# Two-layer trunk: convolution, grouped-query attention with RoPE, routed top-two experts

A Trainium2 kernel in raw Bass, and a series of changes to it. Each change is traced through the code, then its result is given.

The kernel runs a convolution block, a first layer of sixteen routed experts, attention and a second expert layer over 512 tokens held as four tiles of 128 in `x_sb`. Each engine has its own hand-written queue: sync streams weights into the six slots of `wring`, PE multiplies into the eight banks of `ps`, VectorE and ScalarE empty those banks, and GpSimd scatters token numbers and gathers rows. Experts alternate between two sets of buffers in `arena`, and tokens beyond one block of 64 go through `extras`. The attention phase is cut into named units that take banks 5 to 7 in turn, by a list `order` that all engines share. Dependences between engines are semaphore counts that are written out by hand.

## The inputs

The reference program's inputs, by name, type and shape:

~~~text
x: float32 [1, 512, 1024]
positions: int32 [1, 512]
conv_w1: float32 [1, 1024, 2048]
conv_b1: float32 [1, 2048]
conv_dw: float32 [1, 31, 1024]
conv_dwb: float32 [1, 1024]
conv_ln_g: float32 [1, 1024]
conv_ln_b: float32 [1, 1024]
conv_w2: float32 [1, 1024, 1024]
conv_b2: float32 [1, 1024]
kv_w: float32 [1024, 512]
kv_b: float32 [512]
attn_wq: float32 [1, 1024, 1024]
attn_bq: float32 [1, 1024]
attn_sinks: float32 [1, 16]
attn_wo: float32 [1, 1024, 1024]
attn_bo: float32 [1, 1024]
router_w: float32 [1024, 16]
router_b: float32 [16]
moe_w_gate: float32 [2, 16, 1024, 512]
moe_w_up: float32 [2, 16, 1024, 512]
moe_w_down: float32 [2, 16, 512, 1024]
ln_g: float32 [2, 2, 1024]
ln_b: float32 [2, 2, 1024]
~~~

## The kernel

This version passes the check below. Parts that the changes do not touch are left out, as marked.

~~~python
import math
from contextlib import ExitStack
import concourse.bass as bass
from concourse import mybir
F32 = mybir.dt.float32
BF16 = mybir.dt.bfloat16
I32 = mybir.dt.int32
U32 = mybir.dt.uint32
ALU = mybir.AluOpType
ACT = mybir.ActivationFunctionType
AX = mybir.AxisListType
P = 128
D = 1024
S = 512
T = S // P
KD = D // P
CW = 31
HD = 64
HH = HD // 2
NQ = D // HD
NKV = 4
GQ = NQ // NKV
KVD = NKV * HD
E = 16
NG = 4
EPG = E // NG
F = D // 2
DEPTH = 2
CAP = 64
NBLK = S // CAP
TBLK = 2 * E
assert 2 * S // CAP <= E
DVE_TILES = 6
ALPHA = (2.0 * DEPTH) ** 0.25
EPS = 1e-5
NEG = -1e30
THETA = 10000.0
NLN = 5 * T
PB1, PDWB, PGAM, PBET, NPRM = 0, 16, 24, 32, 40
TWO_PI = 2.0 * math.pi
# ... lines 41 to 47 left out
MAGIC = 1.5 * 2 ** 23
def trunk(nc, x_in, positions, conv_w1, conv_b1, conv_dw, conv_dwb, conv_ln_g, conv_ln_b,
# ... lines 50 to 53 left out
    x_dram = nc.dram_tensor("x_dram", [S, D], F32).ap()
    tok_dram = nc.dram_tensor("tok_dram", [E * S, 1], U32).ap()
    y_dram = nc.dram_tensor("y_dram", [TBLK * CAP, D], F32).ap()
    xd_rows = x_dram.rearrange("(t p) d -> p t d", p=P)
    with ExitStack() as ctx:
        def sb(name, shape, dt=F32):
            return ctx.enter_context(nc.sbuf_tensor(name, shape, dt))
        def sem(name):
            return ctx.enter_context(nc.semaphore(name))
# ... lines 63 to 123 left out
        kvrow = rows[:, 2 * D:2 * D + 2 * KVD]
        def view(at, *shape):
            n = math.prod(shape)
            v = arena[:, at:at + n]
            if len(shape) == 2:
                v = v.rearrange("p (a b) -> p a b", a=shape[0])
            if len(shape) == 3:
                v = v.rearrange("p (a b c) -> p a b c", a=shape[0], b=shape[1])
            return v
        PADW = S + CW - 1
# ... lines 134 to 139 left out
        AT = 4096 + KD * PADW + KD * S
# ... lines 141 to 153 left out
        PT = view(10240, KD, P)
        oT = [view(11264 + i * D, KD, P) for i in range(2)]
        xg = [view(i * D, D) for i in range(3)]
        xgT = [view(3072 + i * S, KD, CAP) for i in range(3)]
        sg = [view(4608 + i * 256, 256) for i in range(3)]
        hh = [view(5376 + i * 256, 256) for i in range(3)]
        hT = [view(6144 + i * 256, 2, P) for i in range(3)]
        ysb = [view(6912 + i * S, S) for i in range(3)]
        yg = [[view(at + j * D, D) for j in range(2)] for at in (8448, 8448 + 2 * D, 0, 2 * D)]
        rows_t = view(8448, T, E)
        rows_j = view(8448 + T * E, 2 * T, E)
        cmp7 = view(8448 + 3 * T * E, E, NBLK - 1)
        extras_before = view(8448 + 5 * T * E, E, E)
        ps = ctx.enter_context(nc.psum_tensor("ps", [P, 8, 512], F32))
        s_x = [sem(f"s_x{t}") for t in range(T)]
        s_small = sem("s_small")
# ... lines 170 to 215 left out
        s_tokf = sem("s_tokf")
        s_tokt = sem("s_tokt")
        s_tokT = sem("s_tokT")
        s_wg = [sem(f"s_wg{i}") for i in range(2)]
        s_wu = [sem(f"s_wu{i}") for i in range(2)]
        s_wd = [sem(f"s_wd{i}") for i in range(2)]
        s_idx = sem("s_idx")
        s_xg = [sem(f"s_xg{i}") for i in range(2)]
        s_xt = sem("s_xt")
        s_xgT = sem("s_xgT")
        s_gate = sem("s_gate")
        s_gud = sem("s_gud")
        s_sg = sem("s_sg")
# ... lines 229 to 242 left out
        s_oh = sem("s_oh")
        s_oht = sem("s_oht")
        s_ohTc = sem("s_ohTc")
        s_od = sem("s_od")
        s_oyc = sem("s_oyc")
        s_oy = sem("s_oy")
        s_yg = [sem(f"s_yg{t}") for t in range(T)]
        s_xal = sem("s_xal")
        s_y0g = sem("s_y0g")
        s_cmb = sem("s_cmb")
        s_rope = sem("s_rope")
        s_sin = sem("s_sin")
        s_ropeT = sem("s_ropeT")
        s_wkv = sem("s_wkv")
        s_wq = [sem(f"s_wq{i}") for i in range(2)]
# ... lines 258 to 280 left out
        wq_src = attn_wq[0].rearrange("(p k) n -> p k n", k=KD)
        wo_src = attn_wo[0].rearrange("(k p) n -> p k n", p=P)
        gate_src = moe_w_gate.rearrange("l e (p k) f -> p (l e) (k f)", k=KD)
        up_src = moe_w_up.rearrange("l e (p k) f -> p (l e) (k f)", k=KD)
        down_src = moe_w_down.rearrange("l e (j p) n -> p (l e) j n", p=P)
        def fillers(t):
            plan = [("Xa Xb", "KV R"), ("Q0", "W0"), ("Q1", "KT"), ("QTa W1", "QTb Da Db E")]
            lag = {"X": 1, "K": 1, "Q": 1, "W": -1, "D": -2, "E": -2, "R": -3}
            units = [[[(u, t + lag[u[0]]) for u in part.split()] for part in pair] for pair in plan]
            return [tuple([(u, n) for u, n in part if 0 <= n < T] for part in pair) for pair in units]
        first_units = [(u, 0) for u in "Xa Xb KV Q0 Q1 KT QTa QTb".split()]
        last_units = [("R", T - 3), ("Da", T - 2), ("Db", T - 2), ("E", T - 2), ("W0", T - 1), ("W1", T - 1),
                      ("R", T - 2), ("Da", T - 1), ("Db", T - 1), ("E", T - 1), ("R", T - 1)]
        order = first_units + [u for t in range(T) for pair in fillers(t) for part in pair for u in part] + last_units
        place = {u: (5 + i % 3, i // 3 + 1) for i, u in enumerate(order)}
        def free(pe, u):
            bank, n = place[u]
            if n > 1:
                pe.wait_ge(bank_read[bank - 5], n - 1)
        def full(eng, u):
            bank, n = place[u]
            eng.wait_ge(bank_full[bank - 5], n)
            return bank
        def taken(eng, u):
            bank, n = place[u]
            eng.wait_ge(bank_read[bank - 5], n)
        glu_order = [0, 1, 2, 3, 4, 6, 5, 7]
        def glu_count(c):
            return glu_order.index(c) + 1
        def diag(c):
            return wring[:, 2 + c - DVE_TILES, 0:CW * P].rearrange("p (k n) -> p k n", k=CW)
        def slot(i, *dims):
            v = wring[:, i, :]
            if len(dims) == 1:
                return v.rearrange("p (k n) -> p k n", k=dims[0])
            return v.rearrange("p (k h n) -> p k h n", k=dims[0], h=dims[1])
        def in_register(eng, reg, value):
            if isinstance(value, int):
                return value
            eng.reg_mov(reg, value)
            return eng.snap(reg, min_val=0, max_val=1 << 16)
        @block.sync
        def _(sp):
            for t in range(T):
                sp.dma_start(x_sb[:, t, :], x_rows[:, t, :]).then_inc(s_x[t], 16)
            for i in range(4):
                for h in range(2):
                    sp.dma_start(slot(i, KD, 2)[:, :, h, :],
                                 w1_src[:, :, h, 256 * i:256 * i + 256]).then_inc(s_w1[i], 16)
            for i in range(2):
                sp.dma_start(slot(4 + i, 4), w2_src[:, 4 * i:4 * i + 4, :]).then_inc(s_w2[i], 16)
            def gate(l, e, b):
                sp.dma_start(wring[:, 3 * b, :], gate_src[:, bass.ds(E * l + e, 1), :]).then_inc(s_wg[b], 16)
            def up(l, e, b):
                sp.dma_start(wring[:, 3 * b + 1, :], up_src[:, bass.ds(E * l + e, 1), :]).then_inc(s_wu[b], 16)
            def down(l, e, b):
                sp.dma_start(slot(3 * b + 2, 4), down_src[:, bass.ds(E * l + e, 1), :, :]).then_inc(s_wd[b], 16)
            def experts_from_2(l):
                with sp.Fori(0, (E - 2) // 2) as i:
                    for b in range(2):
                        e = 2 * i + 2 + b
                        sp.wait_ge(s_gud, e + (E * l - 1))
                        gate(l, e, b)
                        up(l, e, b)
                        sp.wait_ge(s_dn, e + (E * l - 1))
                        down(l, e, b)
            sp.wait_ge(s_g1, 2)
            gate(0, 0, 0)
            sp.wait_ge(s_g1, 4)
            up(0, 0, 0)
            sp.wait_ge(s_pec, 1)
            down(0, 0, 0)
            sp.wait_ge(s_pec, 2)
            gate(0, 1, 1)
            sp.wait_ge(s_C, T)
            up(0, 1, 1)
            down(0, 1, 1)
            experts_from_2(0)
            sp.wait_ge(s_gud, E - 1)
            sp.dma_start(slot(0, KD), kv_src).then_inc(s_wkv, 16)
            for t in range(T):
                sp.wait_ge(s_yg[t], 32)
            sp.dma_start(slot(1, KD), wq_src[:, :, 0:512]).then_inc(s_wq[0], 16)
            sp.wait_ge(s_dn, E - 1)
            sp.dma_start(slot(2, KD), wq_src[:, :, 512:1024]).then_inc(s_wq[1], 16)
            sp.wait_ge(s_gud, E)
            sp.dma_start(slot(3, KD), wo_src[:, :, 0:512]).then_inc(s_wo[0], 16)
            sp.dma_start(slot(4, KD), wo_src[:, :, 512:1024]).then_inc(s_wo[1], 16)
            sp.wait_ge(s_dn, E)
            down(1, 1, 1)
            full(sp, ("KV", T - 1))
            gate(1, 0, 0)
            full(sp, ("Q1", T - 1))
            up(1, 0, 0)
            down(1, 0, 0)
            full(sp, ("W1", T - 1))
            gate(1, 1, 1)
            up(1, 1, 1)
            experts_from_2(1)
        @block.tensor
        def _(pe):
            g = ctx.enter_context(pe.register("pe_extra"))
            r_pe = [ctx.enter_context(pe.register(f"pe_r{i}")) for i in range(2)]
            pe.reg_mov(g, 1)
            def transposes(bank, src, signal, count=KD, step=KD):
                for j in range(count):
                    last = pe.transpose(ps[:, bank + j // 4, (j % 4) * P:(j % 4) * P + P],
                                        src(j), ident[:, :])
                last.then_inc(signal, 1)
# ... lines 390 to 424 left out
            def stage_a(t):
                if t >= 1:
                    pe.wait_ge(s_nt, t)
                transposes(0, lambda c: cv[:, c, t * P:(t + 1) * P], s_At)
            def stage_b(t):
                pe.wait_ge(s_nt, t + 1)
                if t >= 1:
                    pe.wait_ge(s_hc, t)
                transposes(2, lambda c: ntok[t % 2][:, c * P:(c + 1) * P], s_Bt)
# ... lines 434 to 444 left out
                                         start=(c == 0), stop=(c == KD - 1))
                last.then_inc(s_C, 1)
            def stage_d(t):
                pe.wait_ge(s_ln, t + 1)
                if t >= 1:
                    pe.wait_ge(s_aff, t)
                    pe.wait_ge(s_rankc, min(t, T - 2))
                transposes(6, lambda j: x_sb[:, t, j::KD], s_Dt)
                pe.wait_ge(s_xTt, t + 1)
                for k in range(KD):
                    last = pe.matmul(ps[:, 6, 0:E], xTt[:, k, :], rw[:, k, :], start=(k == 0), stop=(k == KD - 1))
                last.then_inc(s_lg, 1)
            def rank_products(l, t, bank):
# ... lines 458 to 466 left out
            def stage_r(t):
                if t >= 1:
                    pe.wait_ge(s_rankc, t)
                rank_products(0, t, 7).then_inc(s_rank, 1)
            pe.wait_ge(s_pecv, KD - DVE_TILES)
# ... lines 472 to 488 left out
            def token_table(l):
                pe.wait_ge(s_tokf, l + 1)
                pe.transpose(ps[0:CAP, 1, 0:E * NBLK], tok_f[:, :], ident[:, :]).then_inc(s_tokt, 1)
            def gathered_T(src, signal):
                for j in range(KD):
                    last = pe.transpose(ps[:, 0, j * CAP:(j + 1) * CAP], src[0:CAP, j::KD], ident[0:CAP, 0:CAP])
                last.then_inc(signal, 1)
            def half_products(bank, act, w, signal, first=None):
                for k in range(KD):
                    for h in range(2):
                        mm = pe.matmul(ps[h * CAP:(h + 1) * CAP, bank, 0:256], act[:, k, :],
                                       w[:, k, h * 256:(h + 1) * 256], start=(k == 0), stop=(k == KD - 1))
                        if first is not None and k == 0 and h == 0:
                            mm.then_inc(first, 1)
                mm.then_inc(signal, 1)
            def down_products(bank, act, w, signal):
                for j in range(4):
                    for h in range(2):
                        mm = pe.matmul(ps[h * CAP:(h + 1) * CAP, bank, :],
                                       act[:, j % 2, (j // 2) * CAP:(j // 2 + 1) * CAP],
                                       w[:, j, h * 512:(h + 1) * 512], start=(j == 0), stop=(j == 3))
                mm.then_inc(signal, 1)
            def experts(l):
                M0 = E * l
                W0 = 8 * l
                def stage_t(e, eh, b):
                    gathered = in_register(pe, r_pe[0], 16 * (eh + (W0 + 1)))
                    copied = in_register(pe, r_pe[1], e + M0)
                    pe.wait_ge(s_pool0, 1)
                    pe.wait_ge(s_xg[b], gathered)
                    if not (l == 0 and isinstance(e, int) and e == 0):
                        pe.wait_ge(s_xgT, copied)
                    gathered_T(xg[b], s_xt)
                def stage_g(e, eh, b, first):
                    pe.wait_ge(s_wg[b], 16 * (eh + (W0 + 1)))
                    pe.wait_ge(s_xgT, e + (M0 + 1))
                    if first or l > 0:
                        pe.wait_ge(s_sg, e + M0)
                    half_products(1, xgT[b], slot(3 * b, KD), s_gate, s_gud if first else None)
                def stage_u(e, eh, b, later):
                    pe.wait_ge(s_wu[b], 16 * (eh + (W0 + 1)))
                    if later or l > 0:
                        pe.wait_ge(s_h, e + M0)
                    half_products(2, xgT[b], slot(3 * b + 1, KD), s_up)
                def stage_h(e, b, later=True, last=False):
                    pe.wait_ge(s_h, e + (M0 + 1))
                    if later or l > 0:
                        pe.wait_ge(s_hTc, e + M0)
                    for c in range(2):
                        tr = pe.transpose(ps[:, 3, c * P:(c + 1) * P], hh[b][:, c * P:(c + 1) * P], ident[:, :])
                        if last and c == 0:
                            tr.then_inc(s_gud, 1)
                    tr.then_inc(s_ht, 1)
                def stage_y(e, eh, b, later=True):
                    pe.wait_ge(s_wd[b], 16 * (eh + (W0 + 1)))
                    pe.wait_ge(s_hTc, e + (M0 + 1))
                    if later or l > 0:
                        pe.wait_ge(s_yc, e + M0)
                    down_products(4, hT[b], slot(3 * b + 2, 4), s_dn)
                def extras(e, b, ahead):
                    n = pe.value_load(extra[0:1, l, bass.ds(e, 1)], min_val=0, max_val=NBLK - 1)
                    with pe.If(n > 0):
                        with pe.Fori(0, n):
                            now = pe.snap(g, min_val=1, max_val=4096)
                            gathered = in_register(pe, r_pe[0], now * 16)
                            copied = in_register(pe, r_pe[1], e + (M0 + ahead))
                            pe.wait_ge(s_pool0, 1)
                            pe.wait_ge(s_oxg, gathered)
                            pe.wait_ge(s_xgT, copied)
                            gathered_T(xg[2], s_oxt)
                            pe.wait_ge(s_oxgT, now)
                            half_products(5, xgT[2], slot(3 * b, KD), s_ogate)
                            half_products(6, xgT[2], slot(3 * b + 1, KD), s_oup)
                            pe.wait_ge(s_oh, now)
                            for c in range(2):
                                tr = pe.transpose(ps[:, 3, c * P:(c + 1) * P], hh[2][:, c * P:(c + 1) * P],
                                                  ident[:, :])
                            tr.then_inc(s_oht, 1)
                            pe.wait_ge(s_ohTc, now)
                            pe.wait_ge(s_wd[b], 16 * (e_half(e, b) + (W0 + 1)))
                            pe.wait_ge(s_oyc, now)
                            down_products(7, hT[2], slot(3 * b + 2, 4), s_od)
                            pe.reg_add(g, g, 1)
                def e_half(e, b):
                    return halves[b]
                pe.wait_ge(s_extra, l + 1)
                halves = [0, 0]
                stage_t(0, 0, 0)
                stage_g(0, 0, 0, False)
                stage_u(0, 0, 0, False)
                stage_t(1, 0, 1)
                extras(0, 0, 2)
                def step(e, eh, b, first_h=False, last=False):
                    halves[b] = eh
                    stage_g(e, eh, b, True)
                    stage_h(e - 1, 1 - b, later=not first_h)
                    stage_u(e, eh, b, True)
                    if not last:
                        stage_t(e + 1, eh + b, 1 - b)
                    stage_y(e - 1, eh if b else eh - 1, 1 - b, later=not first_h)
                    extras(e, b, 1 if last else 2)
                step(1, 0, 1, first_h=True)
                with pe.Fori(0, (E - 4) // 2) as i:
                    step(2 * i + 2, i + 1, 0)
                    step(2 * i + 3, i + 1, 1)
                step(E - 2, E // 2 - 1, 0)
                step(E - 1, E // 2 - 1, 1, last=True)
                stage_h(E - 1, 1, last=True)
                stage_y(E - 1, E // 2 - 1, 1)
            token_table(0)
            experts(0)
            def unit(u):
# ... lines 601 to 603 left out
                if kind in ("Xa", "Da"):
                    pe.wait_ge(s_ln, (T if kind == "Xa" else 2 * T) + t + 1)
                if kind in ("Xa", "Xb", "Da", "Db"):
                    j0 = 0 if kind[1] == "a" else 4
# ... lines 608 to 704 left out
        def _(dve):
# ... lines 706 to 708 left out
            def own(ins):
                done[0] += 1
                ins.then_inc(s_dc, 1)
                dve.wait_ge(s_dc, done[0])
# ... lines 713 to 769 left out
            def norm_x(t, n, l, which):
                xt = x_sb[:, t, :]
                moments(lambda h: x_sb[:, t, h * 512:(h + 1) * 512], n, s_mv)
                dve.wait_ge(s_mv, n + 1)
                own(dve.scalar_tensor_tensor(out=xt, in0=xt, scalar=mv[:, n, 0:1], in1=lnrow[:, which, 0, :],
                                             op0=ALU.subtract, op1=ALU.mult))
                dve.wait_ge(s_rs, n + 1)
                dve.scalar_tensor_tensor(out=xt, in0=xt, scalar=rstd[:, n:n + 1], in1=lnrow[:, which, 1, :],
                                         op0=ALU.mult, op1=ALU.add).then_inc(s_ln, 1)
# ... lines 779 to 838 left out
            def table(l):
# ... lines 840 to 861 left out
                own(dve.tensor_reduce(rowf[:, :, :].rearrange("p j t -> p (j t)"), rows_j[:, :, :], AX.X, ALU.add))
                dve.tensor_copy(rowi[:, :, :], rowf[:, :, :]).then_inc(s_rowi, 1)
                own(dve.reciprocal(gsum[:, :], gsum[:, :]))
                dve.tensor_tensor(gate_w[:, :, :], gatev[:, :, :], gsum[:, :].unsqueeze(1).to_broadcast([P, 2, T]),
# ... lines 866 to 893 left out
            def experts(l):
                M0 = E * l
                def copy_t(e, b, later):
                    dve.wait_ge(s_xt, e + (M0 + 1))
                    if later or l > 0:
                        dve.wait_ge(s_up, e + (M0 - 1))
                    dve.tensor_copy(xgT[b].rearrange("p a b -> p (a b)"), ps[:, 0, :]).then_inc(s_xgT, 1)
                def gated(e, b, later):
                    dve.wait_ge(s_up, e + (M0 + 1))
                    dve.wait_ge(s_sg, e + (M0 + 1))
                    if later or l > 0:
                        dve.wait_ge(s_ht, e + (M0 - 1))
                    dve.tensor_tensor(hh[b], sg[b], ps[:, 2, 0:256], ALU.mult).then_inc(s_h, 1)
                def copy_h(e, b, later):
                    dve.wait_ge(s_ht, e + (M0 + 1))
                    if later or l > 0:
                        dve.wait_ge(s_dn, e + (M0 - 1))
                    dve.tensor_copy(hT[b].rearrange("p a b -> p (a b)"), ps[:, 3, 0:256]).then_inc(s_hTc, 1)
                def extras(e):
                    k = dve.value_load(extra[0:1, l, bass.ds(e, 1)], min_val=0, max_val=NBLK - 1)
                    with dve.If(k > 0):
                        with dve.Fori(0, k):
                            now = dve.snap(g, min_val=1, max_val=4096)
                            dve.wait_ge(s_oxt, now + 1)
                            dve.tensor_copy(xgT[2].rearrange("p a b -> p (a b)"), ps[:, 0, :]).then_inc(s_oxgT, 1)
                            dve.wait_ge(s_oup, now)
                            dve.wait_ge(s_osg, now)
                            dve.tensor_tensor(hh[2], sg[2], ps[:, 6, 0:256], ALU.mult).then_inc(s_oh, 1)
                            dve.wait_ge(s_oht, now)
                            dve.tensor_copy(hT[2].rearrange("p a b -> p (a b)"), ps[:, 3, 0:256]).then_inc(s_ohTc, 1)
                            dve.reg_add(g, g, 1)
                dve.wait_ge(s_extra, l + 1)
                copy_t(0, 0, False)
                gated(0, 0, False)
                copy_t(1, 1, False)
                extras(0)
                copy_h(0, 0, False)
                gated(1, 1, False)
                copy_t(2, 0, True)
                extras(1)
                def step(e, b, last=False):
                    copy_h(e - 1, 1 - b, True)
                    gated(e, b, True)
                    if not last:
                        copy_t(e + 1, 1 - b, True)
                    extras(e)
                with dve.Fori(0, (E - 4) // 2) as i:
                    step(2 * i + 2, 0)
                    step(2 * i + 3, 1)
                step(E - 2, 0)
                step(E - 1, 1, last=True)
                copy_h(E - 1, 1, True)
            def combine(l, n):
                dve.wait_ge(s_xal, T * (l + 1))
                for t in range(T):
                    y0, y1 = yg[t]
                    dve.wait_ge(s_yg[t], 32 * (l + 1))
                    own(dve.scalar_tensor_tensor(out=x_sb[:, t, :], in0=y1, scalar=gate_w[:, 1, t:t + 1],
                                                 in1=x_sb[:, t, :], op0=ALU.mult, op1=ALU.add))
                    dve.wait_ge(s_y0g, T * l + t + 1)
                    dve.tensor_tensor(x_sb[:, t, :], x_sb[:, t, :], y0, ALU.add).then_inc(s_cmb, 1)
                    dve.wait_ge(s_cmb, T * l + t + 1)
                    norm_x(t, n + t, l, 1)
            experts(0)
            combine(0, n)
            n += T
            dve.wait_ge(s_ropeT, 1)
# ... lines 961 to 973 left out
            def take(u, n):
                kind, t = u
                if kind == "E":
                    route(1, t)
                    return
                if kind[0] in "XD" or kind in ("KT", "QTa", "QTb"):
                    return
                bank = full(dve, u)
                if kind == "KV":
                    if t >= 1:
                        full(dve, ("KT", t - 1))
                    dve.tensor_tensor(v_sb[:, t, :], ps[:, bank, KVD:2 * KVD], kvrow[:, KVD:2 * KVD], ALU.add)
                    dve.tensor_tensor(k_sb, ps[:, bank, 0:KVD], kvrow[:, 0:KVD], ALU.add
                                      ).then_inc(bank_read[bank - 5], 1)
                    taken(dve, u)
                    own(rotate(t, k_sb.rearrange("p (h d) -> p h d", h=NKV), NKV,
                               (kr[:, :, 0, 0:HH], kr[:, :, 0, HH:HD]), tk))
                    dve.tensor_copy(kr[:, :, 1, :], kr[:, :, 0, :]).then_inc(s_kr, 1)
                elif kind in ("Q0", "Q1"):
                    h = int(kind[1])
                    if t >= 1:
                        full(dve, ("QT" + "ab"[h], t - 1))
                    dve.tensor_tensor(q_sb, ps[:, bank, :], bqrow[:, h * 512:(h + 1) * 512], ALU.add
                                      ).then_inc(bank_read[bank - 5], 1)
                    taken(dve, u)
                    part = qr[:, 8 * h:8 * h + 8, :]
                    rotate(t, q_sb.rearrange("p (h d) -> p h d", h=8), 8,
                           (part[:, :, 0:HH], part[:, :, HH:HD]), tq).then_inc(s_qr, 1)
                elif kind in ("W0", "W1"):
                    h = int(kind[1])
                    dve.wait_ge(s_xb, t + 1)
                    half_x = x_sb[:, t, h * 512:(h + 1) * 512]
                    dve.tensor_tensor(half_x, half_x, ps[:, bank, :], ALU.add).then_inc(bank_read[bank - 5], 1)
                    if h == 1:
                        taken(dve, ("W0", t))
                        taken(dve, ("W1", t))
                        norm_x(t, n + t, 1, 0)
                else:
                    places(1, t, bank)
            def soft(t, kh):
# ... lines 1014 to 1029 left out
                dve.tensor_tensor(exs[:, 0, gq].rearrange("p (r j) -> p r j", r=2), sk, mx, ALU.subtract)
                dve.tensor_scalar(negm[:, gq], mxs[:, gq], -1.0, None, ALU.mult).then_inc(s_negm, 1)
            def normed_probs(t, kh):
                m = NKV * t + kh
# ... lines 1034 to 1059 left out
        def _(act):
# ... lines 1061 to 1071 left out
            def norm_rows(l, w, signal):
                act.dma_start(lnrow[:, w, 0, :], ln_g[l, w].partition_broadcast(P)).then_inc(signal, 16)
                act.dma_start(lnrow[:, w, 1, :], ln_b[l, w].partition_broadcast(P)).then_inc(signal, 16)
# ... lines 1075 to 1103 left out
            act.activation(rope_w[:, 1, :], rope_w[:, 0, :], ACT.Sin, scale=0.5)
            act.activation(rope_w[:, 3, :], rope_w[:, 2, :], ACT.Sin, scale=1.0).then_inc(s_sin, 1)
            def silu_conv(t):
                act.wait_ge(s_Bt, t + 1)
# ... lines 1108 to 1113 left out
            def normed(t):
                act.wait_ge(s_ln, t + 1)
                act.dma_start(xd_rows[:, t, :], x_sb[:, t, :]).then_inc(s_xst, 16)
                act.wait_ge(s_Dt, t + 1)
                act.activation(xTt.rearrange("p a b -> p (a b)"), ps[:, 6:8, :].rearrange("p a b -> p (a b)"),
                               ACT.Copy).then_inc(s_xTt, 1)
                act.wait_ge(s_lg, t + 1)
                act.activation(aff[:, t, :], ps[:, 6, 0:E], ACT.Sigmoid).then_inc(s_aff, 1)
# ... lines 1122 to 1133 left out
            def experts(l):
                M0 = E * l
                def silu(e, b, later):
                    act.wait_ge(s_gate, e + (M0 + 1))
                    if later or l > 0:
                        act.wait_ge(s_h, e + (M0 - 1))
                    act.activation(sg[b], ps[:, 1, 0:256], ACT.Silu).then_inc(s_sg, 1)
                def store(e, eh, b, later):
                    act.wait_ge(s_dn, e + (M0 + 1))
                    if later or l > 0:
                        act.wait_ge(s_y[b], 32 * (eh + 8 * l))
                    act.activation(ysb[b], ps[:, 4, :], ACT.Copy).then_inc(s_yc, 1)
                    act.wait_ge(s_yc, e + (M0 + 1))
                    for h in range(2):
                        act.dma_start(y_dram[bass.ds(e * CAP, CAP), h * 512:(h + 1) * 512],
                                      ysb[b][h * CAP:(h + 1) * CAP, :]).then_inc(s_y[b], 16)
                def extras(e):
                    n = act.value_load(extra[0:1, l, bass.ds(e, 1)], min_val=0, max_val=NBLK - 1)
                    with act.If(n > 0):
                        with act.Fori(0, n):
                            now = act.snap(g, min_val=1, max_val=4096)
                            row = act.snap(nth, min_val=0, max_val=E - 2) * CAP + E * CAP
                            act.wait_ge(s_ogate, now)
                            act.activation(sg[2], ps[:, 5, 0:256], ACT.Silu).then_inc(s_osg, 1)
                            act.wait_ge(s_od, now)
                            act.wait_ge(s_oy, now * 32)
                            act.activation(ysb[2], ps[:, 7, :], ACT.Copy).then_inc(s_oyc, 1)
                            act.wait_ge(s_oyc, now + 1)
                            for h in range(2):
                                act.dma_start(y_dram[bass.ds(row, CAP), h * 512:(h + 1) * 512],
                                              ysb[2][h * CAP:(h + 1) * CAP, :]).then_inc(s_oy, 16)
                            act.reg_add(g, g, 1)
                            act.reg_add(nth, nth, 1)
                act.wait_ge(s_xst, 16 * T * (l + 1))
                for t in range(T):
                    act.activation(x_sb[:, t, :], x_sb[:, t, :], ACT.Copy, scale=ALPHA).then_inc(s_xal, 1)
                act.wait_ge(s_extra, l + 1)
                act.reg_mov(nth, 0)
                silu(0, 0, False)
                extras(0)
                silu(1, 1, False)
                store(0, 0, 0, False)
# ... lines 1176 to 1184 left out
                    store(2 * i + 3, i + 1, 1, True)
                    extras(2 * i + 4)
                    silu(2 * i + 5, 1, True)
                    store(2 * i + 4, i + 2, 0, True)
                    extras(2 * i + 5)
                store(E - 1, E // 2 - 1, 1, True)
                for t in range(T):
                    y0 = yg[t][0]
                    act.wait_ge(s_yg[t], 32 * (l + 1))
                    act.activation(y0, y0, ACT.Copy, scale=gate_w[:, 0, t:t + 1]).then_inc(s_y0g, 1)
            experts(0)
            def take(u):
                kind, t = u
                into = {"Xa": xTt[:, 0:4, :], "Xb": xTt[:, 4:8, :], "Da": xTt[:, 0:4, :], "Db": xTt[:, 4:8, :],
                        "KT": kT[:, :, t * P:(t + 1) * P], "QTa": qT[t % 2][:, 0:4, :],
                        "QTb": qT[t % 2][:, 4:8, :]}.get(kind)
                if kind == "Da":
                    act.wait_ge(s_ln, 2 * T + t + 1)
                    act.dma_start(xd_rows[:, t, :], x_sb[:, t, :]).then_inc(s_xst, 16)
                if kind == "E":
                    bank = full(act, u)
                    act.activation(aff[:, t, :], ps[:, bank, 0:E], ACT.Sigmoid).then_inc(bank_read[bank - 5], 1)
                if into is not None:
                    bank = full(act, u)
                    act.activation(into, ps[:, bank, :].rearrange("p (j n) -> p j n", j=4), ACT.Copy
                                   ).then_inc(bank_read[bank - 5], 1)
# ... lines 1211 to 1220 left out
            def keep_pt(t, kh):
# ... lines 1222 to 1227 left out
                src = ps[:, 2:4, :].rearrange("p a (i s n) -> p (a i) s n", i=2, s=2)[:, :, s0:2, :]
                act.activation(pt, src, ACT.Copy).then_inc(s_PT, 1)
            def keep_o(t, kh):
                m = NKV * t + kh
                act.wait_ge(s_O, m + 1)
                if t >= 2 and kh == 0:
                    full(act, ("W1", t - 2))
                act.activation(oT[t % 2][:, 2 * kh:2 * kh + 2, :], ps[:, 4, 0:256].rearrange("p (j n) -> p j n", j=2),
                               ACT.Copy).then_inc(s_oT, 1)
            for u in first_units:
                take(u)
            for t in range(T):
                exps(t, 0)
                for kh, (early, late) in enumerate(fillers(t)):
                    for u in early:
                        take(u)
                    if kh:
                        keep_o(t, kh - 1)
# ... lines 1246 to 1249 left out
                        exps(t, kh + 1)
                keep_o(t, NKV - 1)
            for u in last_units:
                take(u)
            norm_rows(1, 1, s_rows2)
            experts(1)
            for t in range(T):
                act.wait_ge(s_ln, 3 * T + t + 1)
                act.dma_start(out_rows[:, t, :], x_sb[:, t, :]).then_inc(s_out, 16)
            act.wait_ge(s_out, 16 * T)
        @block.gpsimd
        def _(pool):
            done = [0]
# ... lines 1263 to 1267 left out
            def own(ins):
                done[0] += 1
                ins.then_inc(s_pc, 1)
                pool.wait_ge(s_pc, done[0])
# ... lines 1272 to 1304 left out
            for t in range(T):
                own(pool.tensor_scalar(x_sb[:, t, :], x_sb[:, t, :], ALPHA, None, ALU.mult))
                pool.tensor_tensor(x_sb[:, t, :], x_sb[:, t, :], resrow, ALU.add).then_inc(s_xa, 1)
            pool.wait_ge(s_prC, 1)
            for c in range(DVE_TILES, KD):
                pool.wait_ge(s_g1, c if c < KD - 1 else KD)
                pool.affine_select(out=diag(c), in_=dwT[:, c, 0:CW].unsqueeze(2).to_broadcast([P, CW, P]),
                                   compare_op=ALU.is_equal, fill=0.0, base=0, pattern=[[0, CW], [-1, P]],
# ... lines 1313 to 1331 left out
            pool.tensor_scalar(cflat, cflat, -2.0, 1.0, ALU.mult, ALU.add).then_inc(s_ropeT, 1)
            def inverse_std(n):
                pool.wait_ge(s_mv, n + 1)
                own(pool.tensor_scalar(vareps[:, n:n + 1], mv[:, n, 1:2], EPS, None, ALU.add))
                pool.tensor_tensor(rstd[:, n:n + 1], vareps[:, n:n + 1], half[:, :], ALU.pow).then_inc(s_rs, 1)
            def scatter(l, t):
                if l == 0 and t == 0:
                    pool.wait_ge(s_tokinit, 16)
                pool.wait_ge(s_place, T * l + t + 1)
                for j in range(2):
                    pool.indirect_dma_start(out=tok_dram[:, :],
                                            out_offset=bass.IndirectOffsetOnAxis(ap=place_i[:, j, t:t + 1], axis=0),
                                            in_=tokid[:, t:t + 1], in_offset=None).then_inc(s_scat, 16)
            def token_table(l):
                pool.wait_ge(s_scat, 16 * 2 * T * (l + 1))
                pool.dma_start(tok_r[:, :], tok_dram.rearrange("(p n) a -> p (n a)", p=E * NBLK)).then_inc(s_tokr, 16)
                pool.wait_ge(s_tokT, l + 1)
            def gather_x(where, idx_col, signal):
                pool.indirect_dma_start(out=where[0:CAP, :], out_offset=None, in_=x_dram[:, :],
                                        in_offset=bass.IndirectOffsetOnAxis(ap=idx[:, idx_col:idx_col + 1], axis=0)
                                        ).then_inc(signal, 16)
            def experts(l):
                M0 = E * l
                def gather(e, b, later):
                    if later or l > 0:
                        pool.wait_ge(s_xt, e + (M0 - 1))
                    pool.tensor_copy(idx[:, b:b + 1], tokT[:, bass.ds(e * NBLK, 1)]).then_inc(s_idx, 1)
                    count = in_register(pool, r_pool, e + (M0 + 1))
                    pool.wait_ge(s_xst, 16 * T * (l + 1))
                    pool.wait_ge(s_idx, count)
                    gather_x(xg[b], b, s_xg[b])
                def extras(e):
                    n = pool.value_load(extra[0:1, l, bass.ds(e, 1)], min_val=0, max_val=NBLK - 1)
                    with pool.If(n > 0):
                        pool.reg_mov(nth, 1)
                        with pool.Fori(0, n):
                            now = pool.snap(g, min_val=1, max_val=4096)
                            column = pool.snap(nth, min_val=1, max_val=NBLK - 1) + e * NBLK
                            pool.wait_ge(s_oxt, now)
                            pool.tensor_copy(idx[:, 2:3], tokT[:, bass.ds(column, 1)]).then_inc(s_oidx, 1)
                            pool.wait_ge(s_xst, 16 * T * (l + 1))
                            pool.wait_ge(s_oidx, now)
                            gather_x(xg[2], 2, s_oxg)
                            pool.reg_add(g, g, 1)
                            pool.reg_add(nth, nth, 1)
                gather(0, 0, False)
                gather(1, 1, False)
                pool.wait_ge(s_extra, l + 1)
                extras(0)
                with pool.Fori(0, (E - 2) // 2) as i:
                    gather(2 * i + 2, 0, True)
                    extras(2 * i + 1)
                    gather(2 * i + 3, 1, True)
                    extras(2 * i + 2)
                extras(E - 1)
            def combine(l, n):
                stored = in_register(pool, r_pool, pool.snap(g, min_val=1, max_val=4096) * 32)
                for b in range(2):
                    pool.wait_ge(s_y[b], 32 * 8 * (l + 1))
                pool.wait_ge(s_oy, stored)
                pool.wait_ge(s_rowi, l + 1)
                for t in range(T):
                    for j in range(2):
                        pool.indirect_dma_start(out=yg[t][j], out_offset=None, in_=y_dram[:, :],
                                                in_offset=bass.IndirectOffsetOnAxis(ap=rowi[:, j, t:t + 1], axis=0)
                                                ).then_inc(s_yg[t], 16)
                    if t >= 2:
                        inverse_std(n + t - 2)
                for t in range(T - 2, T):
                    inverse_std(n + t)
            for n in range(2 * T):
                if n >= 2 * T - 2:
                    scatter(0, n - (2 * T - 2))
                inverse_std(n)
            for t in range(2, T):
# ... lines 1407 to 1411 left out
            for t in range(T):
                full(pool, ("Xa", t))
                full(pool, ("Xb", t))
                own(pool.tensor_scalar(x_sb[:, t, :], x_sb[:, t, :], ALPHA, None, ALU.mult))
                pool.tensor_tensor(x_sb[:, t, :], x_sb[:, t, :], resrow, ALU.add).then_inc(s_xb, 1)
                inverse_std(3 * T + t)
                if t >= 2:
                    scatter(1, t - 2)
            for t in range(T - 2, T):
                scatter(1, t)
            token_table(1)
            experts(1)
            combine(1, 4 * T)
_INS = ['x', 'positions', 'conv_w1', 'conv_b1', 'conv_dw', 'conv_dwb', 'conv_ln_g', 'conv_ln_b',
        'conv_w2', 'conv_b2', 'kv_w', 'kv_b', 'attn_wq', 'attn_bq', 'attn_sinks', 'attn_wo', 'attn_bo',
        'router_w', 'router_b', 'moe_w_gate', 'moe_w_up', 'moe_w_down', 'ln_g', 'ln_b']
_OUTS = [((1, 512, 1024), 'float32')]
def kernel(**inputs):
# ... lines 1430 to 1435 left out
    for name in _INS:
        a = _np.ascontiguousarray(inputs[name])
        arrays[f"in_{name}_dram"] = a
        args.append(nc.dram_tensor(f"in_{name}_dram", a.shape, _mybir.dt.from_np(a.dtype), kind="ExternalInput").ap())
    for i, (shape, dtype) in enumerate(_OUTS):
        dt = _mybir.dt.from_np(_np.dtype(dtype))
        args.append(nc.dram_tensor(f"out_{i}_dram", shape, dt, kind="ExternalOutput").ap())
# ... lines 1443 to 1447 left out
~~~

## The check

Each version is built for the chip and then run in the instruction-level simulator with its race detector on. The run must end, and the outputs must be finite and agree with the reference within bounds. A version can fail by a data race (a PSUM bank conflict among them), a semaphore race, a deadlock, NaN or inf, wrong values, a read of memory that it has not written, or a refusal by the build. The simulator fills memory that was never written with NaN and refuses most reads of bytes that still belong to an earlier tile.

## Change 1, to the kernel above

~~~diff
--- before.py
+++ after.py
@@ -159,7 +159,7 @@
         hh = [view(5376 + i * 256, 256) for i in range(3)]
         hT = [view(6144 + i * 256, 2, P) for i in range(3)]
         ysb = [view(6912 + i * S, S) for i in range(3)]
-        yg = [[view(at + j * D, D) for j in range(2)] for at in (8448, 8448 + 2 * D, 0, 2 * D)]
+        yg = [[view(8448 + (2 * i + j) * D, D) for j in range(2)] for i in range(2)]
         rows_t = view(8448, T, E)
         rows_j = view(8448 + T * E, 2 * T, E)
         cmp7 = view(8448 + 3 * T * E, E, NBLK - 1)
@@ -246,9 +246,7 @@
         s_od = sem("s_od")
         s_oyc = sem("s_oyc")
         s_oy = sem("s_oy")
-        s_yg = [sem(f"s_yg{t}") for t in range(T)]
-        s_xal = sem("s_xal")
-        s_y0g = sem("s_y0g")
+        s_yg = [sem(f"s_yg{i}") for i in range(2)]
         s_cmb = sem("s_cmb")
         s_rope = sem("s_rope")
         s_sin = sem("s_sin")
@@ -284,13 +282,13 @@
         up_src = moe_w_up.rearrange("l e (p k) f -> p (l e) (k f)", k=KD)
         down_src = moe_w_down.rearrange("l e (j p) n -> p (l e) j n", p=P)
         def fillers(t):
-            plan = [("Xa Xb", "KV R"), ("Q0", "W0"), ("Q1", "KT"), ("QTa W1", "QTb Da Db E")]
-            lag = {"X": 1, "K": 1, "Q": 1, "W": -1, "D": -2, "E": -2, "R": -3}
-            units = [[[(u, t + lag[u[0]]) for u in part.split()] for part in pair] for pair in plan]
+            plan = [("Xa Xb", "KV R"), ("Q0", "W0"), ("Q1", "KT W1"), ("QTa Da Db", "QTb E")]
+            units = [[[(u, t + (1 if u[0] in "XKQ" else -2 if u == "R" else -1)) for u in part.split()]
+                      for part in pair] for pair in plan]
             return [tuple([(u, n) for u, n in part if 0 <= n < T] for part in pair) for pair in units]
         first_units = [(u, 0) for u in "Xa Xb KV Q0 Q1 KT QTa QTb".split()]
-        last_units = [("R", T - 3), ("Da", T - 2), ("Db", T - 2), ("E", T - 2), ("W0", T - 1), ("W1", T - 1),
-                      ("R", T - 2), ("Da", T - 1), ("Db", T - 1), ("E", T - 1), ("R", T - 1)]
+        last_units = [("W0", T - 1), ("W1", T - 1), ("R", T - 2), ("Da", T - 1), ("Db", T - 1), ("E", T - 1),
+                      ("R", T - 1)]
         order = first_units + [u for t in range(T) for pair in fillers(t) for part in pair for u in part] + last_units
         place = {u: (5 + i % 3, i // 3 + 1) for i, u in enumerate(order)}
         def free(pe, u):
@@ -358,8 +356,8 @@
             experts_from_2(0)
             sp.wait_ge(s_gud, E - 1)
             sp.dma_start(slot(0, KD), kv_src).then_inc(s_wkv, 16)
-            for t in range(T):
-                sp.wait_ge(s_yg[t], 32)
+            for b in range(2):
+                sp.wait_ge(s_yg[b], 32 * 2)
             sp.dma_start(slot(1, KD), wq_src[:, :, 0:512]).then_inc(s_wq[0], 16)
             sp.wait_ge(s_dn, E - 1)
             sp.dma_start(slot(2, KD), wq_src[:, :, 512:1024]).then_inc(s_wq[1], 16)
@@ -944,14 +942,15 @@
                 step(E - 1, 1, last=True)
                 copy_h(E - 1, 1, True)
             def combine(l, n):
-                dve.wait_ge(s_xal, T * (l + 1))
                 for t in range(T):
-                    y0, y1 = yg[t]
-                    dve.wait_ge(s_yg[t], 32 * (l + 1))
-                    own(dve.scalar_tensor_tensor(out=x_sb[:, t, :], in0=y1, scalar=gate_w[:, 1, t:t + 1],
-                                                 in1=x_sb[:, t, :], op0=ALU.mult, op1=ALU.add))
-                    dve.wait_ge(s_y0g, T * l + t + 1)
-                    dve.tensor_tensor(x_sb[:, t, :], x_sb[:, t, :], y0, ALU.add).then_inc(s_cmb, 1)
+                    b = t % 2
+                    dve.wait_ge(s_yg[b], 32 * (2 * l + t // 2 + 1))
+                    y0, y1 = yg[b]
+                    own(dve.tensor_scalar(y0, y0, gate_w[:, 0, t:t + 1], None, ALU.mult))
+                    own(dve.scalar_tensor_tensor(out=y0, in0=y1, scalar=gate_w[:, 1, t:t + 1], in1=y0,
+                                                 op0=ALU.mult, op1=ALU.add))
+                    dve.scalar_tensor_tensor(out=x_sb[:, t, :], in0=x_sb[:, t, :], scalar=ALPHA, in1=y0,
+                                             op0=ALU.mult, op1=ALU.add).then_inc(s_cmb, 1)
                     dve.wait_ge(s_cmb, T * l + t + 1)
                     norm_x(t, n + t, l, 1)
             experts(0)
@@ -1164,9 +1163,6 @@
                                               ysb[2][h * CAP:(h + 1) * CAP, :]).then_inc(s_oy, 16)
                             act.reg_add(g, g, 1)
                             act.reg_add(nth, nth, 1)
-                act.wait_ge(s_xst, 16 * T * (l + 1))
-                for t in range(T):
-                    act.activation(x_sb[:, t, :], x_sb[:, t, :], ACT.Copy, scale=ALPHA).then_inc(s_xal, 1)
                 act.wait_ge(s_extra, l + 1)
                 act.reg_mov(nth, 0)
                 silu(0, 0, False)
@@ -1188,10 +1184,6 @@
                     store(2 * i + 4, i + 2, 0, True)
                     extras(2 * i + 5)
                 store(E - 1, E // 2 - 1, 1, True)
-                for t in range(T):
-                    y0 = yg[t][0]
-                    act.wait_ge(s_yg[t], 32 * (l + 1))
-                    act.activation(y0, y0, ACT.Copy, scale=gate_w[:, 0, t:t + 1]).then_inc(s_y0g, 1)
             experts(0)
             def take(u):
                 kind, t = u
@@ -1390,14 +1382,18 @@
                     pool.wait_ge(s_y[b], 32 * 8 * (l + 1))
                 pool.wait_ge(s_oy, stored)
                 pool.wait_ge(s_rowi, l + 1)
+                def gather_y(t):
+                    if T * l + t >= 2:
+                        pool.wait_ge(s_cmb, T * l + t - 1)
+                    for j in range(2):
+                        pool.indirect_dma_start(out=yg[t % 2][j], out_offset=None, in_=y_dram[:, :],
+                                                in_offset=bass.IndirectOffsetOnAxis(ap=rowi[:, j, t:t + 1], axis=0)
+                                                ).then_inc(s_yg[t % 2], 16)
+                gather_y(0)
+                gather_y(1)
                 for t in range(T):
-                    for j in range(2):
-                        pool.indirect_dma_start(out=yg[t][j], out_offset=None, in_=y_dram[:, :],
-                                                in_offset=bass.IndirectOffsetOnAxis(ap=rowi[:, j, t:t + 1], axis=0)
-                                                ).then_inc(s_yg[t], 16)
-                    if t >= 2:
-                        inverse_std(n + t - 2)
-                for t in range(T - 2, T):
+                    if t + 2 < T:
+                        gather_y(t + 2)
                     inverse_std(n + t)
             for n in range(2 * T):
                 if n >= 2 * T - 2:
~~~

The change cuts yg to two buffer pairs refilled by gather_y, moves the ALPHA and gate_w scalings from ScalarE into combine, and runs the D, E, W1 and R units at other places in the filler order. Two things are to be checked: whether gather_y refills a yg pair only after combine has read it, and whether the new unit order leaves no cycle among the engines' waits.

`combine` passes its first two operations on a pair through `own`, which waits for their completion; the third, the last to read y0, raises `s_cmb` to T*l + t + 1. `gather_y(t)` refills the pair used two tiles before and waits for T*l + t - 1: 1 and 2 for tiles 2 and 3, then 3 and 4 for tiles 0 and 1 of layer 1. Those are the counts of each pair's last reader. Each refill adds 32, and `combine` waits for 32, 64, 96 and 128 on each semaphore. `inverse_std(n + t)` follows `gather_y(t + 2)`, whose count `combine` raises for tile t before that tile's `norm_x`, and precedes `gather_y(t + 3)`, so no refill wait blocks `norm_x`.

`fillers(t)` lists R(t-2), W0(t-1), W1(t-1), then Da, Db and E of t-1. Da waits for `s_ln` of 2*T + t, raised by `norm_x` after W1(t-1), which stands earlier. `keep_o` of tile t waits for W1(t-2), in `fillers(t - 1)`. GpSimd's `scatter(1, t - 2)` needs R(t-2), also ahead of the W1(t) that its preceding `inverse_std` awaits. Sync's 64 needs only layer 0's gathers. These waits all point backward, so no cycle forms.

Verdict: it passes the check.

Result: the version passed the check.

## Change 2, to the kernel above

This one passes the check and is taken as given; a later change starts from it.

~~~diff
--- before.py
+++ after.py
@@ -160,6 +160,7 @@
         hT = [view(6144 + i * 256, 2, P) for i in range(3)]
         ysb = [view(6912 + i * S, S) for i in range(3)]
         yg = [[view(at + j * D, D) for j in range(2)] for at in (8448, 8448 + 2 * D, 0, 2 * D)]
+        spare = view(9472, KD, F)
         rows_t = view(8448, T, E)
         rows_j = view(8448 + T * E, 2 * T, E)
         cmp7 = view(8448 + 3 * T * E, E, NBLK - 1)
@@ -219,6 +220,7 @@
         s_wg = [sem(f"s_wg{i}") for i in range(2)]
         s_wu = [sem(f"s_wu{i}") for i in range(2)]
         s_wd = [sem(f"s_wd{i}") for i in range(2)]
+        s_wspare = sem("s_wspare")
         s_idx = sem("s_idx")
         s_xg = [sem(f"s_xg{i}") for i in range(2)]
         s_xt = sem("s_xt")
@@ -335,15 +337,21 @@
                 sp.dma_start(wring[:, 3 * b + 1, :], up_src[:, bass.ds(E * l + e, 1), :]).then_inc(s_wu[b], 16)
             def down(l, e, b):
                 sp.dma_start(slot(3 * b + 2, 4), down_src[:, bass.ds(E * l + e, 1), :, :]).then_inc(s_wd[b], 16)
+            def gate_2(l):
+                sp.dma_start(spare.rearrange("p k n -> p (k n)"), gate_src[:, E * l + 2, :]).then_inc(s_wspare, 16)
             def experts_from_2(l):
-                with sp.Fori(0, (E - 2) // 2) as i:
+                def load(e, b, own_gate):
+                    sp.wait_ge(s_gud, e + (E * l - 1))
+                    if not own_gate:
+                        gate(l, e, b)
+                    up(l, e, b)
+                    sp.wait_ge(s_dn, e + (E * l - 1))
+                    down(l, e, b)
+                load(2, 0, True)
+                load(3, 1, False)
+                with sp.Fori(0, (E - 4) // 2) as i:
                     for b in range(2):
-                        e = 2 * i + 2 + b
-                        sp.wait_ge(s_gud, e + (E * l - 1))
-                        gate(l, e, b)
-                        up(l, e, b)
-                        sp.wait_ge(s_dn, e + (E * l - 1))
-                        down(l, e, b)
+                        load(2 * i + 4 + b, b, False)
             sp.wait_ge(s_g1, 2)
             gate(0, 0, 0)
             sp.wait_ge(s_g1, 4)
@@ -352,6 +360,8 @@
             down(0, 0, 0)
             sp.wait_ge(s_pec, 2)
             gate(0, 1, 1)
+            sp.wait_ge(s_At, T)
+            gate_2(0)
             sp.wait_ge(s_C, T)
             up(0, 1, 1)
             down(0, 1, 1)
@@ -376,6 +386,7 @@
             full(sp, ("W1", T - 1))
             gate(1, 1, 1)
             up(1, 1, 1)
+            gate_2(1)
             experts_from_2(1)
         @block.tensor
         def _(pe):
@@ -519,12 +530,19 @@
                     if not (l == 0 and isinstance(e, int) and e == 0):
                         pe.wait_ge(s_xgT, copied)
                     gathered_T(xg[b], s_xt)
+                def gate_weights(e, b):
+                    return spare if isinstance(e, int) and e == 2 else slot(3 * b, KD)
                 def stage_g(e, eh, b, first):
-                    pe.wait_ge(s_wg[b], 16 * (eh + (W0 + 1)))
+                    if isinstance(e, int) and e == 2:
+                        pe.wait_ge(s_wspare, 16 * (l + 1))
+                    elif b == 0 and not (isinstance(e, int) and e == 0):
+                        pe.wait_ge(s_wg[0], 16 * (eh + 7 * l))
+                    else:
+                        pe.wait_ge(s_wg[b], 16 * (eh + ((8 - (b == 0)) * l + 1)))
                     pe.wait_ge(s_xgT, e + (M0 + 1))
                     if first or l > 0:
                         pe.wait_ge(s_sg, e + M0)
-                    half_products(1, xgT[b], slot(3 * b, KD), s_gate, s_gud if first else None)
+                    half_products(1, xgT[b], gate_weights(e, b), s_gate, s_gud if first else None)
                 def stage_u(e, eh, b, later):
                     pe.wait_ge(s_wu[b], 16 * (eh + (W0 + 1)))
                     if later or l > 0:
@@ -545,7 +563,7 @@
                     if later or l > 0:
                         pe.wait_ge(s_yc, e + M0)
                     down_products(4, hT[b], slot(3 * b + 2, 4), s_dn)
-                def extras(e, b, ahead):
+                def extras(e, eh, b, ahead):
                     n = pe.value_load(extra[0:1, l, bass.ds(e, 1)], min_val=0, max_val=NBLK - 1)
                     with pe.If(n > 0):
                         with pe.Fori(0, n):
@@ -557,7 +575,7 @@
                             pe.wait_ge(s_xgT, copied)
                             gathered_T(xg[2], s_oxt)
                             pe.wait_ge(s_oxgT, now)
-                            half_products(5, xgT[2], slot(3 * b, KD), s_ogate)
+                            half_products(5, xgT[2], gate_weights(e, b), s_ogate)
                             half_products(6, xgT[2], slot(3 * b + 1, KD), s_oup)
                             pe.wait_ge(s_oh, now)
                             for c in range(2):
@@ -565,32 +583,30 @@
                                                   ident[:, :])
                             tr.then_inc(s_oht, 1)
                             pe.wait_ge(s_ohTc, now)
-                            pe.wait_ge(s_wd[b], 16 * (e_half(e, b) + (W0 + 1)))
+                            pe.wait_ge(s_wd[b], 16 * (eh + (W0 + 1)))
                             pe.wait_ge(s_oyc, now)
                             down_products(7, hT[2], slot(3 * b + 2, 4), s_od)
                             pe.reg_add(g, g, 1)
-                def e_half(e, b):
-                    return halves[b]
                 pe.wait_ge(s_extra, l + 1)
-                halves = [0, 0]
                 stage_t(0, 0, 0)
                 stage_g(0, 0, 0, False)
                 stage_u(0, 0, 0, False)
                 stage_t(1, 0, 1)
-                extras(0, 0, 2)
+                extras(0, 0, 0, 2)
                 def step(e, eh, b, first_h=False, last=False):
-                    halves[b] = eh
                     stage_g(e, eh, b, True)
                     stage_h(e - 1, 1 - b, later=not first_h)
                     stage_u(e, eh, b, True)
                     if not last:
                         stage_t(e + 1, eh + b, 1 - b)
                     stage_y(e - 1, eh if b else eh - 1, 1 - b, later=not first_h)
-                    extras(e, b, 1 if last else 2)
+                    extras(e, eh, b, 1 if last else 2)
                 step(1, 0, 1, first_h=True)
-                with pe.Fori(0, (E - 4) // 2) as i:
-                    step(2 * i + 2, i + 1, 0)
-                    step(2 * i + 3, i + 1, 1)
+                step(2, 1, 0)
+                step(3, 1, 1)
+                with pe.Fori(0, (E - 6) // 2) as i:
+                    step(2 * i + 4, i + 2, 0)
+                    step(2 * i + 5, i + 2, 1)
                 step(E - 2, E // 2 - 1, 0)
                 step(E - 1, E // 2 - 1, 1, last=True)
                 stage_h(E - 1, 1, last=True)
~~~

## Change 3, to the kernel above

~~~diff
--- before.py
+++ after.py
@@ -358,8 +358,8 @@
             experts_from_2(0)
             sp.wait_ge(s_gud, E - 1)
             sp.dma_start(slot(0, KD), kv_src).then_inc(s_wkv, 16)
-            for t in range(T):
-                sp.wait_ge(s_yg[t], 32)
+            for b in range(2):
+                sp.wait_ge(s_yg[b], 32 * 2)
             sp.dma_start(slot(1, KD), wq_src[:, :, 0:512]).then_inc(s_wq[0], 16)
             sp.wait_ge(s_dn, E - 1)
             sp.dma_start(slot(2, KD), wq_src[:, :, 512:1024]).then_inc(s_wq[1], 16)
~~~

The change replaces the sync queue's wait for 32 on each of the T semaphores in s_yg with a wait for 64 on the first two. Two things are to be checked: whether s_yg[0] and s_yg[1] reach 64 before anything that depends on this queue's later loads, and whether the wait covers every read of slot(1, KD) before wq_src overwrites it.

GpSimd's `combine` issues two gathers per tile, each `.then_inc(s_yg[t], 16)`, so every semaphore gains 32 per layer. After layer 0, `s_yg[0]` stands at 32; the other 32 come from `combine(1, 4 * T)`. The wait for `32 * 2` therefore holds the sync queue until layer 1's gathers.

Those gathers wait for `s_y[b]` of 32 * 8 * 2 = 512, hence for the stores of layer 1's experts. PE's first `stage_g` of layer 1 needs `s_wg[0]` of 16 * 9 = 144. Sync has issued eight gate loads there, giving 128; the ninth, `gate(1, 0, 0)`, stands behind the new wait, as do the `wq_src` and `wo_src` loads of attention. Sync waits for GpSimd, GpSimd for ScalarE's stores, ScalarE for PE, and PE for loads that sync has not issued.

`slot(1, KD)` is last read by expert 14's up products and its extras, before `stage_g` of expert 15 raises `s_gud` to 15. By the Trainium skill's TensorE page matmuls complete in program order, so the earlier wait for `E - 1` covers them. The queue stops at `s_yg[0]`: a deadlock.

Verdict: it deadlocks.

Result: the version deadlocked.

~~~text
DeadlockException: Deadlock detected!
simulate(): machine quiescent with 63 timeline(s) still parked — deadlock:
  core 0 I-113: parked on SemWait { wait: SyncWait { sync_type: semaphore, id: 193, ant_name: Some("s_yg0"), wait_mode: sem_ge_imm, wait_value: Some(64), wait_reg: None }, receive_overhead_ns: 0 }
  core 0 I-1651: parked on DeviceAcquire { device: Engine { engine: PE, component: WAIT_STAGE }, role: OTHER, parts: DeviceParts { mask: 65535, mode: 0 } }
  core 0 I-1651: parked on SemWait { wait: SyncWait { sync_type: semaphore, id: 204, ant_name: Some("s_wq0"), wait_mode: sem_ge_imm, wait_value: Some(16), wait_reg: None }, receive_overhead_ns: 29 }
  core 0 I-1652: parked on DeviceAcquire { device: Engine { engine: PE, component: WAIT_STAGE }, role: OTHER, parts: DeviceParts { mask: 65535, mode: 0 } }
[cut]
~~~

## Change 4, on top of change 1

~~~diff
--- before.py
+++ after.py
@@ -159,7 +159,7 @@
         hh = [view(5376 + i * 256, 256) for i in range(3)]
         hT = [view(6144 + i * 256, 2, P) for i in range(3)]
         ysb = [view(6912 + i * S, S) for i in range(3)]
-        yg = [[view(8448 + (2 * i + j) * D, D) for j in range(2)] for i in range(2)]
+        yg = [[view(at + j * D, D) for j in range(2)] for at in (8448, 8448 + 2 * D, 0, 2 * D)]
         rows_t = view(8448, T, E)
         rows_j = view(8448 + T * E, 2 * T, E)
         cmp7 = view(8448 + 3 * T * E, E, NBLK - 1)
@@ -246,7 +246,9 @@
         s_od = sem("s_od")
         s_oyc = sem("s_oyc")
         s_oy = sem("s_oy")
-        s_yg = [sem(f"s_yg{i}") for i in range(2)]
+        s_yg = [sem(f"s_yg{t}") for t in range(T)]
+        s_xal = sem("s_xal")
+        s_y0g = sem("s_y0g")
         s_cmb = sem("s_cmb")
         s_rope = sem("s_rope")
         s_sin = sem("s_sin")
@@ -1163,6 +1165,9 @@
                                               ysb[2][h * CAP:(h + 1) * CAP, :]).then_inc(s_oy, 16)
                             act.reg_add(g, g, 1)
                             act.reg_add(nth, nth, 1)
+                act.wait_ge(s_xst, 16 * T * (l + 1))
+                for t in range(T):
+                    act.activation(x_sb[:, t, :], x_sb[:, t, :], ACT.Copy, scale=ALPHA).then_inc(s_xal, 1)
                 act.wait_ge(s_extra, l + 1)
                 act.reg_mov(nth, 0)
                 silu(0, 0, False)
@@ -1184,6 +1189,10 @@
                     store(2 * i + 4, i + 2, 0, True)
                     extras(2 * i + 5)
                 store(E - 1, E // 2 - 1, 1, True)
+                for t in range(T):
+                    y0 = yg[t][0]
+                    act.wait_ge(s_yg[t], 32 * (l + 1))
+                    act.activation(y0, y0, ACT.Copy, scale=gate_w[:, 0, t:t + 1]).then_inc(s_y0g, 1)
             experts(0)
             def take(u):
                 kind, t = u
@@ -1382,18 +1391,14 @@
                     pool.wait_ge(s_y[b], 32 * 8 * (l + 1))
                 pool.wait_ge(s_oy, stored)
                 pool.wait_ge(s_rowi, l + 1)
-                def gather_y(t):
-                    if T * l + t >= 2:
-                        pool.wait_ge(s_cmb, T * l + t - 1)
+                for t in range(T):
                     for j in range(2):
-                        pool.indirect_dma_start(out=yg[t % 2][j], out_offset=None, in_=y_dram[:, :],
+                        pool.indirect_dma_start(out=yg[t][j], out_offset=None, in_=y_dram[:, :],
                                                 in_offset=bass.IndirectOffsetOnAxis(ap=rowi[:, j, t:t + 1], axis=0)
-                                                ).then_inc(s_yg[t % 2], 16)
-                gather_y(0)
-                gather_y(1)
-                for t in range(T):
-                    if t + 2 < T:
-                        gather_y(t + 2)
+                                                ).then_inc(s_yg[t], 16)
+                    if t >= 2:
+                        inverse_std(n + t - 2)
+                for t in range(T - 2, T):
                     inverse_std(n + t)
             for n in range(2 * T):
                 if n >= 2 * T - 2:
~~~

The change gives yg four buffer pairs with one s_yg semaphore per tile, drops gather_y, and adds ScalarE scalings of x_sb by ALPHA and y0 by gate_w. Two things are to be checked: whether the buffers and s_yg counts that combine and the sync queue use match what the gathers fill and signal, and whether each scaling is applied once and ordered against combine.

VectorE's `combine` is unchanged from the version it starts from: it takes `yg[b]` with b = t % 2 and waits for `32 * (2 * l + t // 2 + 1)` on `s_yg[b]`. The gathers now fill `yg[t]` and raise `s_yg[t]` by 32 per layer. Tiles 0 and 1 of layer 0 still match. Tile 2 would wait for 64 on `s_yg[0]`, which holds 32, and would look in pair 0 instead of pair 2. Sync's wait for 64 stalls too, but it holds back only loads for later work.

At tile 0 `combine` runs `own(dve.tensor_scalar(y0, y0, gate_w[:, 0, t:t + 1], None, ALU.mult))` in place on `yg[0][0]`. ScalarE's new loop scales the same buffer by the same `gate_w`, also in place. Both wait only for `s_yg[0]` of 32; ScalarE's loop has no wait for that VectorE operation, and VectorE's `combine` has no wait on `s_y0g`. Reads and writes of `yg[0][0]` on two engines are unordered: a data race, met before tile 2. `gate_w` also applies twice there, as does ALPHA to `x_sb`.

Verdict: it fails with a data race.

Result: the version failed with a data race.

~~~text
RaceCondition: Single-core race (core 0)
READ(arena) without proper synchronization with prior op WRITE(arena) which is DVE instruction #475, but this READ is only synchronized with DVE instructions through #474.
Prior Instruction I-5114 : DVE TensorScalarPtr wait:S[s_yg0]>=32 out=[dt.float32@arena_set+8448:[[14592, 128], [1, 1024]]] in=[dt.float32@arena_set+8448:[[14592, 128], [1, 1024]], dt.float32@gate_w_set:[[8, 128], [1, 1]]] op0=AluOpType.mult reverse0=False op1=AluOpType.bypass reverse1=False apply_transpose=False is_tensor_scalar_addr=False is_scalar_tensor_tensor=False is_tensor_tensor_scan=False negate_second_output=False  update:S[s_dc]++1
[cut]
~~~

## Change 5, on top of change 2

~~~diff
--- before.py
+++ after.py
@@ -1204,11 +1204,13 @@
                     store(2 * i + 4, i + 2, 0, True)
                     extras(2 * i + 5)
                 store(E - 1, E // 2 - 1, 1, True)
-                for t in range(T):
-                    y0 = yg[t][0]
-                    act.wait_ge(s_yg[t], 32 * (l + 1))
-                    act.activation(y0, y0, ACT.Copy, scale=gate_w[:, 0, t:t + 1]).then_inc(s_y0g, 1)
+            def gated_y(l, t):
+                y0 = yg[t][0]
+                act.wait_ge(s_yg[t], 32 * (l + 1))
+                act.activation(y0, y0, ACT.Copy, scale=gate_w[:, 0, t:t + 1]).then_inc(s_y0g, 1)
             experts(0)
+            for t in range(T - 1):
+                gated_y(0, t)
             def take(u):
                 kind, t = u
                 into = {"Xa": xTt[:, 0:4, :], "Xb": xTt[:, 4:8, :], "Da": xTt[:, 0:4, :], "Db": xTt[:, 4:8, :],
~~~

The change moves ScalarE's scaling of yg[t][0] out of experts into a function gated_y, called after experts(0) for the first T - 1 tiles. Two things are to be checked: whether s_y0g reaches every count that combine waits for in both layers, and whether ScalarE's work after these calls can proceed in step with the tiles that combine finishes.

VectorE's `combine` waits for `s_y0g` of T * l + t + 1: 1 to 4 in layer 0 and 5 to 8 in layer 1. The loop that raised it inside `experts` is gone, and each `gated_y` call raises it by one. The function is new in this diff, whose only call is under `for t in range(T - 1)`. With T = 4 that covers tiles 0, 1 and 2, so the count stops at 3. Tile 3 runs its y1 step and then waits for 4. Layer 1 lacks its calls as well, but that lies later.

ScalarE goes on to `first_units`. Xa and Xb of tile 0 need `s_ln` of T + 1, which the finished tile 0 gives. `place` puts KV at the first use of bank 7 and KT at the second. ScalarE waits for KT, `bank_full[2]` of 2. By `free`, PE writes it only once `bank_read[2]` is 1, raised by VectorE's `take` of KV, behind `combine(0, n)`. ScalarE waits for PE, PE for VectorE, and VectorE for a count that ScalarE has no call left to raise: a deadlock.

Verdict: it deadlocks.

Result: the version deadlocked.

~~~text
DeadlockException: Deadlock detected!
simulate(): machine quiescent with 24 timeline(s) still parked — deadlock:
  core 0 I-136: parked on SemWait { wait: SyncWait { sync_type: semaphore, id: 210, ant_name: Some("bank_full1"), wait_mode: sem_ge_imm, wait_value: Some(10), wait_reg: None }, receive_overhead_ns: 0 }
  core 0 I-1993: parked on SemWait { wait: SyncWait { sync_type: semaphore, id: 214, ant_name: Some("bank_read2"), wait_mode: sem_ge_imm, wait_value: Some(1), wait_reg: None }, receive_overhead_ns: 12 }
  core 0 I-5786: parked on SemWait { wait: SyncWait { sync_type: semaphore, id: 199, ant_name: Some("s_y0g"), wait_mode: sem_ge_imm, wait_value: Some(4), wait_reg: None }, receive_overhead_ns: 7 }
[cut]
~~~
